# A change to a kernel

A Trainium2 kernel in raw Bass. Each change is traced through the code before it is run; then its result is given, and at the end why.

## The inputs

From the reference program:

~~~python
D_MODEL = 1024
BATCH = 1
SEQ = 256
DEPTH = 2
DEC_BATCH = 8
DEC_SEQ = 1
PAST_LEN = 1024
PAGE_SIZE = 128
N_A_LAYERS = DEPTH // 2
N_B_LAYERS = DEPTH - N_A_LAYERS
D_PLE = 256
D_FF = 2816
EPS = 1e-6
SSM_EXPAND = 2
D_INNER = SSM_EXPAND * D_MODEL
SSM_HEAD_DIM = 64
SSM_HEADS = D_INNER // SSM_HEAD_DIM
SSM_GROUPS = 8
HEADS_PER_GROUP = SSM_HEADS // SSM_GROUPS
D_STATE = 128
CONV_W = 4
CONV_DIM = D_INNER + 2 * SSM_GROUPS * D_STATE
SSD_CHUNK = 128
ATT_HEAD_DIM = 64
ATT_HEADS = D_MODEL // ATT_HEAD_DIM
ATT_KV_HEADS = 4
ATT_GROUP = ATT_HEADS // ATT_KV_HEADS
WINDOW = 128
Q_BLOCK = 128
ROPE_THETA = 10000.0
kernel_name = "yoco_mamba2_swa_sink_macaron_decoder_step"
F32 = jnp.float32
~~~

The reference program's inputs, by name, type and shape:

~~~text
x_prompt: float32 [1, 256, 1024]
x_sample: float32 [8, 1, 1024]
state_ssm: float32 [1, 8, 32, 64, 128]
state_conv: float32 [1, 8, 3, 4096]
cache_k: float32 [8, 128, 4, 64]
cache_v: float32 [8, 128, 4, 64]
p_prompt: float32 [2, 1, 256, 256]
p_sample: float32 [2, 8, 1, 256]
ffn1_norm: float32 [2, 1024]
ffn1_wi: float32 [2, 1024, 5632]
ffn1_wo: float32 [2, 2816, 1024]
mix_norm: float32 [2, 1024]
ffn2_norm: float32 [2, 1024]
ffn2_wi: float32 [2, 1024, 5632]
ffn2_wo: float32 [2, 2816, 1024]
ple_norm: float32 [2, 1024]
ple_gate: float32 [2, 1024, 1024]
ple_proj: float32 [2, 256, 1024]
ssm_in: float32 [1, 1024, 6176]
ssm_conv_w: float32 [1, 4, 4096]
ssm_conv_b: float32 [1, 4096]
ssm_dt_bias: float32 [1, 32]
ssm_a_log: float32 [1, 32]
ssm_d: float32 [1, 32]
ssm_norm: float32 [1, 2048]
ssm_out: float32 [1, 2048, 1024]
kv_norm: float32 [1024]
w_kv: float32 [1024, 512]
k_norm: float32 [64]
w_q: float32 [1, 1024, 1024]
q_norm: float32 [1, 64]
attn_sinks: float32 [1, 16]
w_o: float32 [1, 1024, 1024]
~~~

## The kernel

This version passes the check below. Parts that the changes do not touch are left out, as marked.

~~~python
from contextlib import ExitStack
import numpy as np
import concourse.bass as bass
from concourse import mybir
F32 = mybir.dt.float32
F32R = mybir.dt.float32r
ACT = mybir.ActivationFunctionType
ALU = mybir.AluOpType
AX = mybir.AxisListType
P = 128
D = 1024
KT = D // P
T = 256
SEQS = 8
N = T + SEQS
FT = 2816 // P
EPS = 1e-6
HEADS = 32
XT = 16
G = 8
CT = 32
WINDOW = 128
AH = 16
RING = 4
# ... lines 25 to 32 left out
A0, _a = {}, 0
for _name, _n in STAGES:
    A0[_name] = _a
# ... lines 36 to 42 left out
HREADY = {"f1o0": 0, "sout": FT, "f2o0": FT + XT, "f1o1": 2 * FT + XT, "o": 3 * FT + XT, "f2o1": 3 * FT + XT + 8}
HEAD_TILES, HEAD_BATCH = 10, 5
C_ID, C_TRI, C_ONE, C_BLK, C_ROT, C_COS, C_SIN, C_MASK = 0, 128, 256, 384, 512, 640, 640 + N, 640 + 2 * N
C_IND, C_SEL = C_MASK + 384, C_MASK + 388
C_EPS = C_SEL + G
C_WIN = C_EPS + 1
NC_ = C_WIN + 38
G_F1, G_MIX, G_F2, G_PLE, G_KV = 0, 16, 32, 48, 64
# ... lines 51 to 64 stand in the diff
                 y_out, ssm_p, conv_p, kv_p, ssm_s, conv_s, k_old, v_old, kv_new):
    dtx_rows = nc.dram_tensor("dtx_rows", (SEQS, XT * P), F32, kind="Internal").ap()
    with ExitStack() as ctx:
        def sb(name, shape, dt=F32):
            return ctx.enter_context(nc.sbuf_tensor(name, shape, dt))
        def sem(name):
            return ctx.enter_context(nc.semaphore(name))
# ... lines 72 to 78 left out
        with nc.sbuf_tensor("h0", [P, 4, XT * P], F32) as h0buf_:
            h0buf = [h0buf_[:, b, :] for b in range(4)]
        hh = sb("hh", [P, FT, N], F32R)
        hl = sb("hl", [P, FT, N], F32R)
        xact = sb("xact", [P, CT, N])
        with nc.sbuf_tensor("xh2", [P, KT, N], F32R) as xh2, nc.sbuf_tensor("xl2", [P, KT, N], F32R) as xl2:
            pass
        zs = sb("zs", [P, XT, N])
# ... lines 87 to 91 left out
        vs = sb("vs", [P, NV])
        avec = sb("avec", [P, 1])
        gsq = sb("gsq", [P, 2, N])
        small = sb("small", [P, 1024])
        bank = [ctx.enter_context(nc.psum_tensor(f"bank{b}", [P, 512], F32)) for b in range(8)]
        ident, tri, ones = cs[:, C_ID:C_ID + P], cs[:, C_TRI:C_TRI + P], cs[:, C_ONE:C_ONE + P]
        eps = cs[:, C_EPS:C_EPS + 1]
# ... lines 99 to 105 left out
        a_free = sem("a_free")
# ... lines 107 to 116 left out
        hh_ready = sem("hh_ready")
        hl_ready = sem("hl_ready")
# ... lines 119 to 125 left out
        dve_step = sem("dve_step")
# ... lines 127 to 134 left out
        dt_d_step = sem("dt_d_step")
        dt_a_step = sem("dt_a_step")
        dec_sum = sem("dec_sum")
        dec_act = sem("dec_act")
        pre_p = sem("pre_p")
        pre_d = sem("pre_d")
        pre_a = sem("pre_a")
# ... lines 142 to 144 left out
        h0_landed = [sem(f"h0_landed{b}") for b in range(4)]
        h0_used = sem("h0_used")
        y_dec = sem("y_dec")
# ... lines 148 to 159 left out
        z_silu = sem("z_silu")
        gated = sem("gated")
        gated_sq = sem("gated_sq")
        gated_sum = sem("gated_sum")
        gated_var = sem("gated_var")
        gated_std = sem("gated_std")
        gn_ready = sem("gn_ready")
        st_out = [sem("st_out0"), sem("st_out1")]
        conv_out = sem("conv_out")
# ... lines 169 to 190 left out
        s_max = sem("s_max")
        s_exp = sem("s_exp")
        s_prob = sem("s_prob")
        p_tr = sem("p_tr")
# ... lines 195 to 200 stand in the diff
        o_ = N
        dtT = [small[:, o_ + 32 * c:o_ + 32 * c + 32] for c in range(2)]
        o_ += 64
        da4 = [small[:, o_ + P * c:o_ + P * c + P] for c in range(2)]
        tok = sb("tok", [P, 2, 3, HEADS])
        da_bc = sb("da_bc", [P, SEQS, HEADS])
        da_d = sb("da_d", [P, XT, SEQS])
        dt_d = sb("dt_d", [P, XT, SEQS])
        dtx_d = sb("dtx_d", [P, XT, SEQS])
        bc_d = sb("bc_d", [P, G, SEQS])
        b_d = sb("b_d", [P, G, SEQS])
        c_d = sb("c_d", [P, G, SEQS])
        t1d = sb("t1d", [P, XT, SEQS])
        state = sb("state", [P, 2, 256])
        decraw = sb("decraw", [P, CT, SEQS])
        tail = sb("tail", [P, CT, 3])
        zf = zs[:, :, :].rearrange("p k n -> p (k n)")
        convs = zf[:, 8 * N:8 * N + 768].rearrange("p (k w s) -> p k w s", k=CT, w=3)
        dgl = zf[0:64, 12 * N:12 * N + 256].rearrange("p (s h) -> p s h", s=SEQS)
        cwork = zf[:, 13 * N:13 * N + 256].rearrange("p (k s) -> p k s", k=CT)
        csum = xact[:, :, T:N]
# ... lines 222 to 226 left out
        cum4 = hl[:, 17, 0:2 * P]
# ... lines 228 to 253 left out
        def link(eng, step, count, ins):
            count[0] += 1
            ins.then_inc(step, 1)
            eng.wait_ge(step, count[0])
# ... lines 258 to 278 left out
        def _(pe):
# ... lines 280 to 285 left out
            def unit_a(stage, i, j, b_wait=None, x_wait=False, rh=xh, rl=xl, kv_wait=False, banks=4):
                u, _, s = unit(U0[stage], i, j)
                out = bank[(A0[stage] + j) % banks]
                pe.wait_ge(lo_ready, u + 1)
                pe.wait_ge(a_free, A0[stage] + j + 4 * i + 5 - banks)
                if b_wait is not None:
                    pe.wait_ge(b_free, 8 * b_wait + (A0[stage] + j) % 4 + 1)
                for k in range(KT):
                    if x_wait:
                        pe.wait_ge(xl_ready, XREADY[stage] + k + 1)
                    if kv_wait:
                        pe.wait_ge(kvl_ready, k + 1)
                    mm = split_products(out[:, 0:N], s, k, rh[:, k, :], rl[:, k, :], k == 0, k == KT - 1)
                mm.then_inc(unit_used, 1)
# ... lines 300 to 343 left out
            def decode_scores(q, kp):
# ... lines 345 to 349 left out
                for b in range(2):
                    hs = slice(64 * b, 64 * b + 64)
                    c_ = 8 * q + 4 * kp
                    mm = pe.matmul(bank[b][:, c_:c_ + 4], kc[hs, kp, q, :], qf[hs, 4 * kp:4 * kp + 4, T + q], start=True, stop=True)
                if q == SEQS - 1 and kp == 1:
                    mm.then_inc(dec_p, 1)
            def decode_values(q):
                if q == 0:
                    pe.wait_ge(dec_d, 4)
                for kp in range(2):
                    for b in range(2):
                        c_ = 8 * q + 4 * kp
                        mm = pe.matmul(bank[0][64 * b:64 * b + 64, c_:c_ + 4], vc[:, q, 64 * (2 * kp + b):64 * (2 * kp + b) + 64],
# ... lines 363 to 386 left out
            def unit_b(stage, u, s, kt, where, order, first, hready):
# ... lines 388 to 391 left out
                for m in order:
# ... lines 393 to 396 left out
                    mm = split_products(bank[m][:, 0:N], s, m, rh, rl, first, False)
                mm.then_inc(unit_used, 1)
            def stage_b(stage, n, after):
# ... lines 400 to 412 left out
                for m in range(KT):
                    for j in (n - 2, n - 1):
                        mm = split_products(bank[m][:, 0:N], (U0[stage] + j) % RING, m, hh[:, j, :], hl[:, j, :], False, j == n - 1)
                    if m < KT - 1:
                        mm.then_inc(b_done, 1)
                mm.then_inc(unit_used, 2)
            def embed(stage, layer):
                pe.wait_ge(pl_ready, layer + 1)
                for j in range(2):
                    u, _, s = unit(U0[stage], 0, j)
                    pe.wait_ge(lo_ready, u + 1)
                    for m in range(4):
                        a = A0[stage] + 4 * j + m
                        pe.wait_ge(a_free, a + 1)
                        for k in range(2):
                            mm = split_products(bank[a % 4][:, 0:N], s, 2 * m + k, ph[:, k, :], pl[:, k, :], k == 0, k == 1)
                        mm.then_inc(unit_used if m == 3 else pj_done, 1)
            def chunk_in(k):
# ... lines 431 to 437 left out
                pe.transpose(bank[4][:, 384:512], xact[:, 2 * g + 1, r], ident).then_inc(ssd_in, 1)
# ... lines 439 to 441 left out
                pe.matmul(bank[5][:, 0:512], diffLg[k % 2], diffR[c], start=True, stop=False)
                pe.matmul(bank[5][:, 0:512], ident_r, mask_r.unsqueeze(1).to_broadcast([P, 4, P]), start=False, stop=True).then_inc(ssd_diff, 1)
            def chunk_out(k):
# ... lines 445 to 451 stand in the diff
                for h in range(4):
                    pe.matmul(yb[64 * (h % 2):64 * (h % 2) + 64, 256 * (h // 2) + 128 * c:256 * (h // 2) + 128 * c + 128],
                              xdt[k % 2][:, 64 * h:64 * h + 64], Dm[k % 2][:, 128 * h:128 * h + 128],
# ... lines 455 to 457 left out
                mm = pe.matmul(bank[3][:, 0:256], cbb[k % 2][:, 128:256], xte[k % 2], start=True, stop=True)
                if c == 1:
                    mm = pe.matmul(bank[3][:, 256:512], xact[:, 24 + g, 128:256], h1, start=True, stop=True)
                mm.then_inc(ssd_part, 1)
            def add_inter(g):
                pe.wait_ge(ssd_isc, g + 1)
                for n_ in range(2):
                    mm = pe.matmul(bank[6 + g % 2][:, 256 * n_ + 128:256 * n_ + 256], isc[:, 128 * n_:128 * n_ + 128], ident,
                                   start=False, stop=True, skip_group_check=True)
                mm.then_inc(ssd_tr, 1)
            def decode_state(q):
                pe.wait_ge(h0_landed[q % 4], 16 * (q // 4 + 1))
                for j in range(XT):
                    mm = pe.matmul(bank[2][:, 8 * j + q:8 * j + q + 1], h0buf[q % 4][:, 128 * j:128 * j + 128],
# ... lines 472 to 510 stand in the diff
                if 0 <= k < 2 * G:
                    chunk_in(k)
                if 0 <= k - 3 < 2 * G and k % 2 == 1:
                    add_inter((k - 3) // 2)
                if 0 <= k - 1 < 2 * G:
# ... lines 516 to 527 stand in the diff
            embed("pp0", 0)
            stage_b("f2o0", FT, "pg0")
            first_units_p("pg0", 2)
            ffn_in("f1i1", None, rh=xh2, rl=xl2)
            for j in range(4):
                unit_a("kv", 0, j, kv_wait=(j == 0))
            stage_b("f1o1", FT, "q")
            for t in range(HEAD_TILES + 6):
                if t < KT:
                    unit_a("q", 0, t, 3 if t < 4 else None, x_wait=(t == 0))
                if t == 0:
                    pe.wait_ge(b_free, 8 * 4)
                    for c in range(2):
                        for n_ in range(2):
                            mm = pe.transpose(bank[7][:, 256 * c + 128 * n_:256 * c + 128 * n_ + 128], vf[:, n_, 128 * c:128 * c + 128], ident)
                    mm.then_inc(v_tr, 1)
# ... lines 544 to 554 left out
            def scores(e):
                t, b = e // 2, e % 2
                hs = slice(64 * b, 64 * b + 64)
# ... lines 558 to 563 left out
                pe.matmul(bank[4 + b][:, 128:384], qf[hs, t, 128:256], k[:, 0:256], start=True, stop=True).then_inc(s_done, 1)
            def transposes(e):
# ... lines 566 to 568 left out
                for n_ in range(3):
                    mm = pe.transpose(bank[6 + e % 2][:, 128 * n_:128 * n_ + 128], sm[e % 3][:, 128 * n_:128 * n_ + 128], ident)
                mm.then_inc(p_tr, 1)
            def weighted_sum(e):
                t, b = e // 2, e % 2
                pe.wait_ge(p_read, e + 1)
                if t >= 2 and b == 0:
                    pe.wait_ge(hl_ready, HREADY["o"] + t - 1)
                ob = bank[2 + t % 2][64 * b:64 * b + 64, :]
                v_ = slice(64 * (2 * (t // 4) + b), 64 * (2 * (t // 4) + b) + 64)
                pe.matmul(ob[:, 0:128], vtok[:, 0, v_], pT_[e % 2][:, 0:128], start=True, stop=True)
                pe.matmul(ob[:, 128:256], vtok[:, 0, v_], pT_[e % 2][:, 128:256], start=True, stop=False)
                pe.matmul(ob[:, 128:256], vtok[:, 1, v_], pT_[e % 2][:, 256:384], start=False, stop=True).then_inc(pv_done, 1)
# ... lines 582 to 584 left out
            for e in range(AH + 3):
                if 0 <= e - 2 < AH:
                    transposes(e - 2)
                if 0 <= e - 3:
                    weighted_sum(e - 3)
# ... lines 590 to 596 stand in the diff
            stage_b("f2o1", FT, "pg1")
            first_units_p("pg1", 5)
        @block.scalar
        def _(act):
            steps = [0]
            def round_unit(u, q, s):
                act.wait_ge(raw_landed[s], q * 16 + 16)
                act.wait_ge(unit_used, u + 1)
                act.activation(whi[:, s, :], raw[:, s, :], ACT.Copy).then_inc(hi_ready, 1)
            def ahead(stage, i, j):
                if U0[stage] + RING + j < NU:
                    round_unit(*unit(U0[stage] + RING, i, j))
# ... lines 609 to 616 left out
            def high_x(m, gain, xh=xh):
                act.activation(xh[:, m, :], x[:, m, :], ACT.Copy, scale=vs[:, gain + m:gain + m + 1]).then_inc(xh_ready, 1)
            def square_x(m):
                act.activation(sq3[:, m, :], x[:, m, :], ACT.Square).then_inc(sq_ready, 1)
# ... lines 621 to 673 left out
            def split_p(layer):
                act.wait_ge(p_landed, 16 * (layer + 1))
                act.activation(ph[:, :, :], gsq[:, :, :], ACT.Copy).then_inc(ph_ready, 1)
            def head_square(n_, tile, a):
                act.wait_ge(a_free, a + 1 + 4)
                if n_ < 2:
                    act.wait_ge(hl_ready, HREADY["o"])
                else:
                    act.wait_ge(head_sum, n_ - 1)
                act.activation(aw[:, n_ % 2, :], tile, ACT.Square).then_inc(head_sq, 1)
            def head_root(batch):
# ... lines 685 to 687 left out
                act.activation(aw[0:20, 3, :], bank[5][0:20, 0:N], ACT.Sqrt, scale=1.0 / 64, bias=eps[0:20]).then_inc(head_std, 1)
# ... lines 689 to 697 left out
            ahead_all("f1o0", FT)
            split_x(G_MIX, 0, "f1o0", FT)
            ahead("sin", 0, 0)
            root("sin")
# ... lines 702 to 707 stand in the diff
                one = (lambda a: a[:, p, :]) if isinstance(i, int) else (lambda a: a[:, bass.ds(tile, 1), :].rearrange("p a n -> p (a n)"))
                act.activation(one(xact)[:, 0:T], xraw[:, p, 3:259], ACT.Identity, scale=cw3(i, p, tile), bias=cb(i, p, tile)).then_inc(conv_first, 1)
            def cw3(i, p, tile):
                c = V_CW + 3 * CT
                return vs[:, c + p:c + p + 1] if isinstance(i, int) else vs[:, bass.ds(tile + c, 1)]
            def cb(i, p, tile):
                return vs[:, V_CB + p:V_CB + p + 1] if isinstance(i, int) else vs[:, bass.ds(tile + V_CB, 1)]
            def conv_silu(i, p, tile):
                t_ = xact[:, p, 0:T] if isinstance(i, int) else xact[:, bass.ds(tile, 1), 0:T].rearrange("p a n -> p (a n)")
                act.activation(t_, t_, ACT.Silu).then_inc(conv_act, 1)
            def conv_body(i, j0):
                for p in range(4):
                    ahead("sin", *((0, j0 + p) if isinstance(i, int) else (i - 1, j0 + p)))
                    first = isinstance(i, int) and p == 0
                    if not first:
                        act.wait_ge(conv_sum, 3 * (i * 4) + 3 * p)
                    tap_last(i, p, i * 4 + p)
                    if not first:
                        conv_silu(i, p - 1, i * 4 + (p - 1))
            conv_body(0, 1)
            with act.Fori(1, CT // 4) as i:
                conv_body(i, 5)
            act.wait_ge(conv_sum, 3 * CT)
# ... lines 731 to 758 stand in the diff
                if 0 <= k < 2 * G:
                    if k + 1 < 2 * G:
                        select(k + 1)
                    act.wait_ge(ssd_diff, k + 1)
                    if k >= 2:
                        act.wait_ge(ssd_part, k - 1)
                    act.activation(Dm[k % 2], bank[5][:, 0:512], ACT.Exp).then_inc(ssd_exp, 1)
                if s_ in NORM_AT:
                    g = NORM_AT.index(s_)
# ... lines 768 to 786 stand in the diff
            act.wait_ge(gated_sum, 8)
            act.dma_start(gsq[:, :, :], pT[0]).then_inc(p_landed, 16)
            ffn_in("f2i0", "f2o0", 1, lambda: split_p(0))
# ... lines 790 to 794 left out
            def kv_high():
                for m in range(KT):
                    act.activation(xh[:, m, :], x[:, m, :], ACT.Copy, scale=vs[:, G_KV + m:G_KV + m + 1]).then_inc(kvh_ready, 1)
# ... lines 798 to 811 left out
            def decode_exp():
                act.wait_ge(dec_a_go, 1)
                act.activation(dP, dS, ACT.Exp, bias=dm[:, 1:2], accum_out=dm[:, 2:3])
                act.activation(dm[:, 3:4], dm[:, 1:2], ACT.Exp, bias=vs[:, V_SINKD:V_SINKD + 1]).then_inc(dec_a, 1)
# ... lines 816 to 847 left out
        def _(dve):
            steps = [0]
# ... lines 850 to 852 left out
            def ahead(stage, i, j):
                if U0[stage] + RING + j < NU:
                    low_unit(*unit(U0[stage] + RING, i, j))
# ... lines 856 to 884 left out
            def take(dst, stage, j, i=0, cols=slice(0, N), signal=True, banks=4):
                dve.wait_ge(unit_used, U0[stage] + j + 4 * i + 1 + RING)
                ins = dve.tensor_tensor(dst, bank[(A0[stage] + j) % banks][:, cols], rstd[:, cols], ALU.mult)
                return ins.then_inc(a_free, 1) if signal else ins
# ... lines 889 to 988 left out
            t_, e_, m_, r_, s_, s2_, a_ = (zs[0:64, k, :] for k in range(7))
# ... lines 990 to 992 left out
            dve.wait_ge(unit_used, U0["sin"] + 1 + RING)
            dve.tensor_tensor(t_, bank[A0["sin"] % 4][0:64, 0:N], rstd[0:64, :], ALU.mult).then_inc(a_free, 1)
            dve.wait_ge(a_free, A0["sin"] + 1 + 4)
# ... lines 996 to 1001 left out
            dt_step(dve.tensor_tensor(s_, e_, r_, ALU.mult))
            dt_step(dve.tensor_tensor(s2_, s_, s_, ALU.mult))
            dt_step(dve.tensor_scalar(a_, s2_, 1.0 / 17, None, ALU.mult))
            for k in (15, 13, 11, 9, 7, 5, 3):
                dt_step(dve.scalar_tensor_tensor(out=a_, in0=a_, scalar=1.0 / k, in1=s2_, op0=ALU.add, op1=ALU.mult))
            dt_step(dve.scalar_tensor_tensor(out=a_, in0=a_, scalar=1.0, in1=s_, op0=ALU.add, op1=ALU.mult))
            dt_step(dve.scalar_tensor_tensor(out=a_, in0=a_, scalar=2.0, in1=m_, op0=ALU.mult, op1=ALU.add))
# ... lines 1009 to 1014 stand in the diff
                    i_ = i - 1
                    dst = decraw[:, bass.ds(tile, 1), :].rearrange("p a n -> p (a n)")
                else:
                    i_ = 0
                    dst = decraw[:, tile, :]
                take(xraw[:, p, 3:259], "sin", j, i_, slice(0, T), signal=False).then_inc(conv_raw, 1)
                take(dst, "sin", j, i_, slice(T, N))
            def conv_taps(i, p):
                tile = p if i is None else i * 4 + p
                fixed = i is None or isinstance(i, int)
                xr = xraw[:, p % 4, :]
                out = xact[:, tile, 0:T] if fixed else xact[:, bass.ds(tile, 1), 0:T].rearrange("p a n -> p (a n)")
                tl = tail[:, tile, :] if fixed else tail[:, bass.ds(tile, 1), :].rearrange("p a n -> p (a n)")
                dve.wait_ge(conv_first, tile + 1)
                dve.tensor_copy(tl, xr[:, T:T + 3])
                for k in range(3):
                    w = vs[:, V_CW + CT * k + tile:V_CW + CT * k + tile + 1] if fixed else vs[:, bass.ds(tile + (V_CW + CT * k), 1)]
                    if k > 0:
                        dve.wait_ge(conv_sum, tile * 3 + k)
                    dve.scalar_tensor_tensor(out=out, in0=xr[:, k:k + T], scalar=w, in1=out, op0=ALU.mult, op1=ALU.add).then_inc(conv_sum, 1)
            def conv_body(i, j0):
                for p in range(4):
                    conv_in(i, p, j0 + p)
                    if p > 0 or not isinstance(i, int):
# ... lines 1039 to 1087 stand in the diff
                ind = lambda n0, n1: cs[n0:n1, C_IND:C_IND + 4].unsqueeze(2).to_broadcast([n1 - n0, 4, P])
                cum_ = cum4[:, P * c:P * c + P].bitcast(F32)
                dve.tensor_tensor(R[0:64], cum_[0:64].unsqueeze(1).to_broadcast([64, 4, P]), ind(0, 64), ALU.mult)
                dve.tensor_copy(R[64:128], ind(64, 128))
# ... lines 1092 to 1110 stand in the diff
                link(dve, dve_step, steps, dve.tensor_tensor(t1d[:, :, :], bank[2][:, 0:128].rearrange("p (k s) -> p k s", k=XT), da_d[:, :, :], ALU.mult))
                link(dve, dve_step, steps, dve.tensor_tensor(dt_d[:, :, :].rearrange("p (g t) s -> p g t s", g=G), bc_d[:, :, :].unsqueeze(2).to_broadcast([P, G, 2, SEQS]),
                                                             dtx_d[:, :, :].rearrange("p (g t) s -> p g t s", g=G), ALU.mult))
                link(dve, dve_step, steps, dve.tensor_tensor(t1d[:, :, :], t1d[:, :, :], dt_d[:, :, :], ALU.add))
                xd = xact[:, 0:XT, T:N]
                link(dve, dve_step, steps, dve.tensor_tensor(xd, xd, vs[:, V_D:V_D + XT].unsqueeze(2).to_broadcast([P, XT, SEQS]), ALU.mult))
                dve.tensor_tensor(xd, xd, t1d[:, :, :], ALU.add).then_inc(y_dec, 1)
# ... lines 1118 to 1121 left out
            def chunk_in(k):
# ... lines 1123 to 1130 left out
                dve.tensor_tensor(by_head(xte[k % 2]), by_head(bank[4][:, 256:512]), heads(tok[:, c, 1, 4 * g:4 * g + 4]), ALU.mult).then_inc(ssd_read, 1)
            def carry(k):
# ... lines 1133 to 1139 left out
                dve.tensor_tensor(by_head(isc), by_head(bank[3][:, 256:512]), heads(tok[:, 1, 0, 4 * g:4 * g + 4]), ALU.mult).then_inc(ssd_isc, 1)
# ... lines 1141 to 1143 left out
                dve.tensor_tensor(state[:, g % 2, :], h1, bank[3][:, 0:256], ALU.add).then_inc(ssd_carry, 1)
            def decay(k):
                dve.wait_ge(ssd_exp, k + 1)
                dve.wait_ge(ssd_read, k + 1)
                dve.tensor_tensor(by_head(Dm[k % 2]), by_head(Dm[k % 2]), cbb[k % 2][:, 0:128].unsqueeze(1).to_broadcast([P, 4, P]), ALU.mult).then_inc(ssd_mm, 1)
            def finish(g):
                dve.wait_ge(ssd_tr, g + 1)
                for n_ in range(2):
                    xt_ = xact[:, 2 * g + n_, 0:T]
                    ins = dve.scalar_tensor_tensor(out=xt_, in0=xt_, scalar=vs[:, V_D + 2 * g + n_:V_D + 2 * g + n_ + 1],
                                                   in1=bank[6 + g % 2][:, 256 * n_:256 * n_ + 256], op0=ALU.mult, op1=ALU.add)
# ... lines 1155 to 1170 stand in the diff
                if 0 <= k - 3 < 2 * G and k % 2 == 1:
                    finish((k - 3) // 2)
                if 0 <= k < 2 * G:
# ... lines 1174 to 1189 stand in the diff
                    ins.then_inc(dtx_row, 1)
            ahead_all("sout", XT)
            add_b("sout", XT, 1.0, G_F2, "f2i0")
            ffn_in("f2i0", "f2o0", 1, lambda: low_p(0))
# ... lines 1194 to 1222 left out
            def decode_step(n_):
# ... lines 1224 to 1239 left out
                else:
                    for b in range(2):
                        hs = slice(64 * b, 64 * b + 64)
# ... lines 1243 to 1245 left out
                        ins = dve.tensor_tensor(o32[hs].rearrange("p (k i) s -> p s k i", k=2), od3,
# ... lines 1247 to 1271 left out
            for e in range(AH + 4):
# ... lines 1273 to 1289 left out
                if e >= 5 and e % 2 == 1:
                    t = (e - 5) // 2
                    dve.wait_ge(hh_ready, HREADY["o"] + t + 1)
                    dve.tensor_tensor(hl[:, t, 0:T], bank[2 + t % 2][:, 0:T], hh[:, t, 0:T].bitcast(F32), ALU.subtract).then_inc(hl_ready, 1)
# ... lines 1294 to 1301 left out
        def _(pool):
            steps = [0]
            def add_squares(stage):
# ... lines 1305 to 1308 left out
                pool.tensor_tensor(two(0), two(0), two(2), ALU.add).then_inc(sq_pair, 1)
                pool.wait_ge(sq_ready, first + 8)
                pool.tensor_tensor(two(4), two(4), two(6), ALU.add).then_inc(sq_pair, 1)
                pool.wait_ge(sq_pair, n + 2)
                pool.tensor_tensor(two(0), two(0), two(4), ALU.add).then_inc(sq_pair, 1)
                pool.wait_ge(sq_pair, n + 3)
                pool.tensor_tensor(sq3[:, 0, :], sq3[:, 0, :], sq3[:, 1, :], ALU.add).then_inc(sq_pair, 1)
# ... lines 1316 to 1318 left out
            add_squares("sin")
            pool.wait_ge(sums_done, 2)
            for q in range(4):
                pool.dma_start(h0buf[q], ssm0[q]).then_inc(h0_landed[q], 16)
            pool.wait_ge(dec_sum, 1)
            pool.wait_ge(conv_sum, 3 * CT)
            pool.dma_start(conv_p, tail[:, :, :]).then_inc(conv_out, 16)
            pool.dma_start(conv_s[:, :, 0:2, :], convs[:, :, 1:3, :]).then_inc(conv_out, 16)
            pool.dma_start(conv_s[:, :, 2, :], decraw[:, :, :]).then_inc(conv_out, 16)
            for q in range(4, SEQS):
                pool.wait_ge(h0_used, q - 3)
                pool.dma_start(h0buf[q % 4], ssm0[q]).then_inc(h0_landed[q % 4], 16)
            for g in range(G):
                pool.wait_ge(ssd_carry, 2 * g + 2)
                pool.dma_start(ssm_p[:, 256 * g:256 * g + 256], state[:, g % 2, :]).then_inc(st_out[g % 2], 16)
            pool.wait_ge(dtx_row, 1)
            pool.dma_start(dtx_rows, dtxt).then_inc(dtx_out, 16)
            pool.wait_ge(dtx_out, 16)
            pool.wait_ge(pre_a, 3)
            pool.wait_ge(ssd_y, G)
            for q in range(SEQS):
                if q > 0:
                    pool.wait_ge(late_out, 16 * q)
                pool.dma_start(lateA, ssm0[q]).then_inc(late_in[0], 16)
                pool.dma_start(lateB, dtx_rows[q:q + 1, :].to_broadcast([P, XT * P])).then_inc(late_in[1], 16)
# ... lines 1344 to 1352 left out
            pool.wait_ge(gn_ready, XT)
# ... lines 1354 to 1362 left out
            pool.dma_start(kv_new[0], kf[:, :, T:N]).then_inc(kv_out, 16)
            pool.dma_start(kv_new[1], vf[:, :, T:N]).then_inc(kv_out, 16)
# ... lines 1365 to 1435 left out
    ssm0 = a["state_ssm"][0].transpose(0, 3, 1, 2).reshape(SEQS, P, XT * P)
# ... lines 1437 to 1444 left out
    ins = {k: nc.dram_tensor(k, v_.shape, mybir.dt.from_np(v_.dtype), kind="ExternalInput").ap() for k, v_ in arrays.items()}
# ... lines 1446 to 1463 left out
~~~

## The check

Each version is built for the chip and then run in the instruction-level simulator with its race detector on. The run must end, and the outputs must be finite and agree with the reference within bounds. A version can fail by a data race, a semaphore race, a deadlock, NaN or inf, wrong values, a read of memory that it has not written, or a refusal by the build. The simulator fills memory that was never written with NaN and refuses most reads of bytes that still belong to an earlier tile.

## Change 1, to the kernel above

~~~diff
--- before.py
+++ after.py
@@ -51,14 +51,15 @@
 V_CW, V_CB, V_D, V_NG, V_ALOG, V_DTB, V_KN, V_QN, V_SINKD, V_SINK = 72, 200, 232, 248, 264, 265, 266, 267, 268, 269
 NV = 269 + AH
 DT_STEPS = 18
-CHUNK0 = 3
-H0_AT = 2
-NORM_AT = [11, 12, 13, 14, 16, 17, 19, 21]
+CHUNK0 = 1
+H0_AT = 9
+NORM_AT = [12, 13, 14, 15, 16, 17, 18, 19]
 ROOT_AFTER = {1: (0, 2), 3: (2, 4), 5: (4, 6), 6: (6, 7), 7: (7, 8)}
-APPLY_AT = [13, 14, 15, 16, 18, 19, 20, 21]
-Z_AT = list(range(12)) + [15, 16, 17, 18]
-SILU_AT = {9: (0, 8), 16: (8, 12), 19: (12, 16)}
-SLOTS = NORM_AT[-1] + 1
+APPLY_AT = [14, 15, 16, 17, 18, 19, 20, 20]
+Z_AT = list(range(12)) + [13, 14, 15, 16]
+SILU_AT = {9: (0, 8), 15: (8, 12), 17: (12, 16)}
+DEC_AT = 17
+SLOTS = 21
 def unit(base, i, j):
     return base + j + 4 * i, (base + j) // RING + i, (base + j) % RING
 def trunk_kernel(nc, weights, xT, pT, cst, vec, convst, ssm0, kcT, vc_in, ck, cv,
@@ -195,6 +196,9 @@
         p_read = sem("p_read")
         dec_o = sem("dec_o")
         dec_l = sem("dec_l")
+        dn_d = sem("dn_d")
+        dn_a = sem("dn_a")
+        dn_p = sem("dn_p")
         pv_done = sem("pv_done")
         block = ctx.enter_context(nc.Block())
         dd = small[0:64, 0:N]
@@ -445,7 +449,7 @@
                 g, c = k // 2, k % 2
                 yb = bank[6 + g % 2]
                 pe.wait_ge(ssd_mm, k + 1)
-                if k == 0:
+                if k == 2:
                     pe.wait_ge(pre_d, 6)
                 if g >= 2 and c == 0:
                     pe.wait_ge(ssd_y, g - 1)
@@ -472,39 +476,41 @@
                                    c_d[:, j // 2, q:q + 1], start=True, stop=True)
                 mm.then_inc(h0_used, 1)
             def norm_sums(g):
+                if g == 0:
+                    pe.wait_ge(pre_d, 6)
                 pe.wait_ge(gated_sq, g + 1)
                 if g > 0:
                     pe.wait_ge(gated_var, g)
-                pe.matmul(bank[2][:, 0:N], ones, gsq[:, 0, :], start=True, stop=False)
-                pe.matmul(bank[2][:, 0:N], ones, gsq[:, 1, :], start=False, stop=True).then_inc(gated_sum, 1)
+                pe.matmul(bank[1][:, 0:T], ones, gsq[:, 0, 0:T], start=True, stop=False)
+                pe.matmul(bank[1][:, 0:T], ones, gsq[:, 1, 0:T], start=False, stop=True).then_inc(gated_sum, 1)
             ffn_in("f1i0", None)
             stage_b("f1o0", FT, "sin")
             first_units("sin", 5, 0)
+            pe.wait_ge(dt_d_step, DT_STEPS)
+            pe.transpose(bank[4][:, 0:64], dd[:, 0:128], ident[0:64, 0:64])
+            pe.transpose(bank[4][:, 64:128], dd[:, 128:256], ident[0:64, 0:64]).then_inc(pre_p, 1)
+            pe.wait_ge(pre_d, 1)
+            for c in range(2):
+                dta = da4[c][:, 0:HEADS]
+                pe.matmul(bank[5][:, 64 * c:64 * c + 32], tri, dta, start=True, stop=True)
+                pe.matmul(bank[5][:, 64 * c + 32:64 * c + 64], ones, dta, start=True, stop=True)
+                mm = pe.matmul(bank[6][:, 128 * c:128 * c + 128], da4[c], tri, start=True, stop=True)
+            mm.then_inc(pre_p, 1)
             with pe.Fori(0, 7) as i:
                 for j in range(5, 9):
                     unit_a("sin", i, j)
             def z_unit(s_):
                 if s_ in Z_AT:
-                    unit_a("sin", 0, 33 + Z_AT.index(s_), banks=2)
-            pe.transpose(bank[4][:, 0:64], dd[:, 0:128], ident[0:64, 0:64])
-            pe.transpose(bank[4][:, 64:128], dd[:, 128:256], ident[0:64, 0:64]).then_inc(pre_p, 1)
-            z_unit(0)
-            pe.wait_ge(pre_d, 1)
-            for c in range(2):
-                dta = da4[c][:, 0:HEADS]
-                pe.matmul(bank[5][:, 64 * c:64 * c + 32], tri, dta, start=True, stop=True)
-                pe.matmul(bank[5][:, 64 * c + 32:64 * c + 64], ones, dta, start=True, stop=True)
-                mm = pe.matmul(bank[2][:, 128 * c:128 * c + 128], da4[c], tri, start=True, stop=True)
-            mm.then_inc(pre_p, 1)
-            z_unit(1)
-            pe.wait_ge(pre_d, 3)
-            pe.wait_ge(a_free, A0["sin"] + 33 + 4)
-            pe.matmul(bank[7][:, 0:256], ones[32:64, :], dgl[32:64], start=True, stop=True)
-            pe.matmul(bank[6][:, 0:256], ones[0:32, :], dgl[0:32], start=True, stop=True)
-            pe.matmul(bank[3][:, 0:64], ones, bc_d[:, :, :], start=True, stop=True).then_inc(pre_p, 1)
-            pe.wait_ge(pre_d, 5)
-            for s_ in range(2, SLOTS):
+                    unit_a("sin", 0, 33 + Z_AT.index(s_), banks=1)
+            for s_ in range(SLOTS):
                 z_unit(s_)
+                if s_ == 3:
+                    pe.wait_ge(pre_d, 5)
+                    pe.matmul(bank[7][:, 0:256], ones[32:64, :], dgl[32:64], start=True, stop=True)
+                    pe.matmul(bank[2][:, 0:256], ones[0:32, :], dgl[0:32], start=True, stop=True)
+                    pe.matmul(bank[1][:, 0:64], ones, bc_d[:, :, :], start=True, stop=True).then_inc(pre_p, 1)
+                if s_ == H0_AT:
+                    pe.wait_ge(pre_d, 6)
                 if 0 <= s_ - H0_AT < SEQS:
                     decode_state(s_ - H0_AT)
                 k = s_ - CHUNK0
@@ -516,12 +522,18 @@
                     chunk_out(k - 1)
                 if s_ in NORM_AT:
                     norm_sums(NORM_AT.index(s_))
-                if s_ == SLOTS - 2:
+                if s_ == DEC_AT + 1:
+                    pe.wait_ge(dn_a, 1)
+                    sq_ = t1d[:, :, :].rearrange("p (g t) s -> p g t s", g=G)
+                    pe.matmul(bank[2][:, 0:64], ones, sq_[:, :, 0, :], start=True, stop=False)
+                    pe.matmul(bank[2][:, 0:64], ones, sq_[:, :, 1, :], start=False, stop=True).then_inc(dn_p, 1)
+                if s_ == SLOTS - 1:
                     pe.wait_ge(ssd_y, G)
                     for j in range(XT):
                         mm = pe.transpose(bank[3 + j // 4][0:SEQS, 128 * (j % 4):128 * (j % 4) + 128], dtx_d[:, j, :], ident)
                     mm.then_inc(dtx_tr, 1)
             pe.wait_ge(gated_var, G)
+            pe.wait_ge(dec_l, 1)
             pe.wait_ge(dtx_row, 1)
             stage_b("sout", XT, "f2i0")
             ffn_in("f2i0", 1)
@@ -590,7 +602,7 @@
                 if e + 2 < AH:
                     scores(e + 2)
                 decode_step(e)
-            pe.wait_ge(dec_l, 1)
+            pe.wait_ge(dec_l, 2)
             stage_b("o", 8, "f2i1")
             ffn_in("f2i1", 4)
             embed("pp1", 1)
@@ -702,6 +714,10 @@
             act.activation(avec[0:32, :], vs[0:32, V_ALOG:V_ALOG + 1], ACT.Exp).then_inc(dt_a_step, 1)
             act.wait_ge(dt_d_step, 2)
             act.activation(zs[0:64, 1, :], zs[0:64, 1, :], ACT.Exp).then_inc(dt_a_step, 1)
+            act.wait_ge(pre_p, 2)
+            act.activation(cum4, bank[6][:, 0:256], ACT.Copy).then_inc(pre_a, 1)
+            act.wait_ge(pre_d, 2)
+            act.activation(tok[:, :, :, :], tok[:, :, :, :], ACT.Exp).then_inc(pre_a, 1)
             act.preload_act_table(ACT.Silu)
             def tap_last(i, p, tile):
                 act.wait_ge(conv_raw, tile + 1)
@@ -731,28 +747,23 @@
             act.activation(xact[:, CT - 1, 0:T], xact[:, CT - 1, 0:T], ACT.Silu).then_inc(conv_act, 1)
             act.wait_ge(dec_sum, 1)
             act.activation(csum, csum, ACT.Silu).then_inc(dec_act, 1)
-            ahead("sin", 0, 33)
-            act.wait_ge(pre_p, 2)
-            act.activation(cum4, bank[2][:, 0:256], ACT.Copy).then_inc(pre_a, 1)
-            act.wait_ge(pre_d, 4)
-            act.activation(tok[:, :, :, :], tok[:, :, :, :], ACT.Exp).then_inc(pre_a, 1)
-            ahead("sin", 0, 34)
             def select(k):
                 g, c = k // 2, k % 2
                 if k >= 2:
                     act.wait_ge(ssd_diff, k - 1)
                 act.activation(diffLg[k % 2], diffL[c].bitcast(F32), ACT.Copy, scale=cs[:, C_SEL + g:C_SEL + g + 1]).then_inc(ssd_sel, 1)
-            act.wait_ge(pre_d, 5)
+            act.wait_ge(pre_d, 3)
             select(0)
-            act.wait_ge(pre_d, 6)
-            act.activation(da_d[:, :, :], da_d[:, :, :], ACT.Exp)
-            act.activation(da_bc[:, :, :], da_bc[:, :, :], ACT.Exp).then_inc(pre_a, 1)
             def zsilu(t0, t1):
                 act.wait_ge(a_free, A0["sin"] + 33 + t1 + 4)
                 act.activation(zs[:, t0:t1, :], zs[:, t0:t1, :], ACT.Silu).then_inc(z_silu, 1)
-            for s_ in range(2, SLOTS):
+            for s_ in range(SLOTS):
                 if s_ in Z_AT:
                     ahead("sin", 0, 33 + Z_AT.index(s_))
+                if s_ == 4:
+                    act.wait_ge(pre_d, 6)
+                    act.activation(da_d[:, :, :], da_d[:, :, :], ACT.Exp)
+                    act.activation(da_bc[:, :, :], da_bc[:, :, :], ACT.Exp).then_inc(pre_a, 1)
                 if s_ in SILU_AT:
                     zsilu(*SILU_AT[s_])
                 k = s_ - CHUNK0
@@ -768,19 +779,27 @@
                     act.wait_ge(gated, g + 1)
                     if g > 0:
                         act.wait_ge(gated_sum, g)
-                    act.activation(gsq[:, :, :], zs[:, 2 * g:2 * g + 2, :], ACT.Square).then_inc(gated_sq, 1)
+                    act.activation(gsq[:, :, 0:T], zs[:, 2 * g:2 * g + 2, 0:T], ACT.Square).then_inc(gated_sq, 1)
                     act.wait_ge(gated_sum, g + 1)
-                    act.activation(xact[:, 2 * g, :], bank[2][:, 0:N], ACT.Identity, scale=1.0 / 256, bias=eps).then_inc(gated_var, 1)
+                    act.activation(xact[:, 2 * g, 0:T], bank[1][:, 0:T], ACT.Identity, scale=1.0 / 256, bias=eps).then_inc(gated_var, 1)
                     if g in ROOT_AFTER:
                         g0, g1 = ROOT_AFTER[g]
                         act.wait_ge(gated_var, g + 1)
-                        v_ = xact[:, 2 * g0:2 * g1 - 1:2, :]
+                        v_ = xact[:, 2 * g0:2 * g1 - 1:2, 0:T]
                         act.activation(v_, v_, ACT.Sqrt).then_inc(gated_std, 1)
-                if s_ in APPLY_AT:
-                    g = APPLY_AT.index(s_)
+                for g in [g for g in range(G) if APPLY_AT[g] == s_]:
                     for t in (2 * g, 2 * g + 1):
                         act.wait_ge(gn_ready, t + 1)
-                        act.activation(hh[:, t, :], zs[:, t, :], ACT.Copy).then_inc(hh_ready, 1)
+                        act.activation(hh[:, t, 0:T], zs[:, t, 0:T], ACT.Copy).then_inc(hh_ready, 1)
+                if s_ == DEC_AT + 1:
+                    act.wait_ge(dn_d, 1)
+                    act.activation(t1d[:, :, :], zs[:, :, T:N], ACT.Square).then_inc(dn_a, 1)
+                if s_ == DEC_AT + 2:
+                    act.wait_ge(dn_p, 1)
+                    act.activation(c_d[:, :, :], bank[2][:, 0:64], ACT.Sqrt, scale=1.0 / 256, bias=eps).then_inc(dn_a, 1)
+                if s_ == DEC_AT + 3:
+                    act.wait_ge(dn_d, 2)
+                    act.activation(hh[:, 0:XT, T:N], zs[:, :, T:N], ACT.Copy).then_inc(dn_a, 1)
             ahead_all("sout", XT)
             act.wait_ge(dtx_out, 16)
             split_x(G_F2, 1, "sout", XT)
@@ -1009,6 +1028,16 @@
             link(dve, dve_step, steps, dve.tensor_scalar(avec[0:32, :], avec[0:32, :], -1.0, None, ALU.mult))
             dt_step(dve.tensor_scalar(dd, a_, avec[0:64, :], None, ALU.mult))
             assert n_dt[0] == DT_STEPS
+            dve.wait_ge(pre_p, 1)
+            for c in range(2):
+                dve.tensor_copy(dtT[c], bank[4][:, 64 * c + 32:64 * c + 64])
+                ins = dve.tensor_copy(da4[c].rearrange("p (k h) -> p k h", k=4), bank[4][:, 64 * c:64 * c + 32].unsqueeze(1).to_broadcast([P, 4, HEADS]))
+            ins.then_inc(pre_d, 1)
+            dve.wait_ge(pre_p, 2)
+            cum_ps = bank[5][:, 0:128].rearrange("p (c k h) -> p c k h", c=2, k=2)
+            dve.tensor_copy(tok[:, :, 0, :], cum_ps[:, :, 0, :])
+            link(dve, dve_step, steps, dve.tensor_copy(tok[:, :, 2, :], cum_ps[:, :, 1, :]))
+            dve.tensor_tensor(tok[:, :, 1, :], tok[:, :, 2, :], tok[:, :, 0, :], ALU.subtract).then_inc(pre_d, 1)
             def conv_in(i, p, j):
                 tile = i * 4 + p
                 if not isinstance(i, int):
@@ -1039,49 +1068,11 @@
                         conv_taps(i, p - 1)
                     ahead("sin", *((0, j0 + p) if isinstance(i, int) else (i - 1, j0 + p)))
             conv_body(0, 1)
-            with dve.Fori(1, CT // 4) as i:
-                conv_body(i, 5)
-            conv_taps(None, CT - 1)
-            dve.wait_ge(pre_p, 1)
-            for c in range(2):
-                dve.tensor_copy(dtT[c], bank[4][:, 64 * c + 32:64 * c + 64])
-                ins = dve.tensor_copy(da4[c].rearrange("p (k h) -> p k h", k=4), bank[4][:, 64 * c:64 * c + 32].unsqueeze(1).to_broadcast([P, 4, HEADS]))
-            ins.then_inc(pre_d, 1)
-            for k in (0, 32):
-                ins = dve.tensor_tensor(dgl[k:k + 32], ident[k:k + 32, k:k + 32].unsqueeze(1).to_broadcast([32, SEQS, HEADS]),
-                                        dd[k:k + 32, T:N].unsqueeze(2).to_broadcast([32, SEQS, HEADS]), ALU.mult)
-            ins.then_inc(pre_d, 1)
-            cw_ = lambda k: vs[:, V_CW + CT * k:V_CW + CT * k + CT].unsqueeze(2).to_broadcast([P, CT, SEQS])
-            link(dve, dve_step, steps, dve.tensor_tensor(csum, decraw[:, :, :], cw_(3), ALU.mult))
-            link(dve, dve_step, steps, dve.tensor_tensor(csum, csum, vs[:, V_CB:V_CB + CT].unsqueeze(2).to_broadcast([P, CT, SEQS]), ALU.add))
-            for k in range(3):
-                link(dve, dve_step, steps, dve.tensor_tensor(cwork, convs[:, :, k, :], cw_(k), ALU.mult))
-                ins = dve.tensor_tensor(csum, csum, cwork, ALU.add)
-                if k < 2:
-                    link(dve, dve_step, steps, ins)
-            ins.then_inc(dec_sum, 1)
-            def z_take(s_):
-                if s_ == 8:
-                    dve.wait_ge(conv_out, 48)
-                if s_ in Z_AT:
-                    t = Z_AT.index(s_)
-                    take(zs[:, t, :], "sin", 33 + t, banks=2)
-                    ahead("sin", 0, 33 + t)
-            z_take(0)
-            dve.wait_ge(dec_act, 1)
-            dve.tensor_copy(b_d[:, :, :], xact[:, 16:24, T:N])
-            link(dve, dve_step, steps, dve.tensor_copy(c_d[:, :, :], xact[:, 24:32, T:N]))
-            dve.tensor_tensor(bc_d[:, :, :], b_d[:, :, :], c_d[:, :, :], ALU.mult).then_inc(pre_d, 1)
-            dve.wait_ge(pre_p, 2)
-            cum_ps = bank[5][:, 0:128].rearrange("p (c k h) -> p c k h", c=2, k=2)
-            dve.tensor_copy(tok[:, :, 0, :], cum_ps[:, :, 0, :])
-            link(dve, dve_step, steps, dve.tensor_copy(tok[:, :, 2, :], cum_ps[:, :, 1, :]))
-            dve.tensor_tensor(tok[:, :, 1, :], tok[:, :, 2, :], tok[:, :, 0, :], ALU.subtract).then_inc(pre_d, 1)
             dve.tensor_copy(ident_r, ident)
             dve.tensor_scalar(mask_r, tri, -1.0, 1e30, ALU.add, ALU.mult)
             dve.wait_ge(pre_a, 1)
             for k in (32, 96):
-                ins = dve.tensor_tensor(cum4[k:k + 32], bank[2][k:k + 32, 0:256], cum4[k:k + 32].bitcast(F32), ALU.subtract)
+                ins = dve.tensor_tensor(cum4[k:k + 32], bank[6][k:k + 32, 0:256], cum4[k:k + 32].bitcast(F32), ALU.subtract)
             link(dve, dve_step, steps, ins)
             for c in range(2):
                 R = diffR[c].rearrange("p (k l) -> p k l", k=4)
@@ -1092,19 +1083,48 @@
                 dve.tensor_copy(diffL[c][0:64], ones[0:64])
                 ins = dve.tensor_scalar(diffL[c][64:128], cum_[64:128], -1.0, None, ALU.mult)
             ins.then_inc(pre_d, 1)
-            z_take(1)
             dve.wait_ge(pre_a, 2)
             dve.tensor_tensor(tok[:, :, 1, :], tok[:, :, 1, :], small[:, N:N + 64].rearrange("p (c h) -> p c h", c=2), ALU.mult).then_inc(tok_ready, 1)
-            dve.wait_ge(pre_p, 3)
-            for b in range(2):
-                hs = slice(64 * b, 64 * b + 64)
-                spread = lambda ps: ps[hs, 0:256].rearrange("p (s k b) -> p b k s", s=SEQS, b=2)[:, b]
-                dve.tensor_copy(da_d[hs, :, :], spread(bank[6]))
-                ins = dve.tensor_copy(dt_d[hs, :, :], spread(bank[7]))
-            link(dve, dve_step, steps, ins)
-            dve.tensor_tensor(dtx_d[:, :, :], xact[:, 0:16, T:N], dt_d[:, :, :], ALU.mult)
-            dve.tensor_copy(bc_d[:, :, :], bank[3][:, 0:64])
-            dve.tensor_copy(da_bc[:, :, :], bank[6][:, 0:256]).then_inc(pre_d, 1)
+            with dve.Fori(1, CT // 4) as i:
+                conv_body(i, 5)
+            conv_taps(None, CT - 1)
+            def decode_conv():
+                cw_ = lambda k: vs[:, V_CW + CT * k:V_CW + CT * k + CT].unsqueeze(2).to_broadcast([P, CT, SEQS])
+                link(dve, dve_step, steps, dve.tensor_tensor(csum, decraw[:, :, :], cw_(3), ALU.mult))
+                link(dve, dve_step, steps, dve.tensor_tensor(csum, csum, vs[:, V_CB:V_CB + CT].unsqueeze(2).to_broadcast([P, CT, SEQS]), ALU.add))
+                for k in range(3):
+                    link(dve, dve_step, steps, dve.tensor_tensor(cwork, convs[:, :, k, :], cw_(k), ALU.mult))
+                    ins = dve.tensor_tensor(csum, csum, cwork, ALU.add)
+                    if k < 2:
+                        link(dve, dve_step, steps, ins)
+                ins.then_inc(dec_sum, 1)
+                for k in (0, 32):
+                    ins = dve.tensor_tensor(dgl[k:k + 32], ident[k:k + 32, k:k + 32].unsqueeze(1).to_broadcast([32, SEQS, HEADS]),
+                                            dd[k:k + 32, T:N].unsqueeze(2).to_broadcast([32, SEQS, HEADS]), ALU.mult)
+                ins.then_inc(pre_d, 1)
+            def decode_bc():
+                dve.wait_ge(dec_act, 1)
+                dve.tensor_copy(b_d[:, :, :], xact[:, 16:24, T:N])
+                link(dve, dve_step, steps, dve.tensor_copy(c_d[:, :, :], xact[:, 24:32, T:N]))
+                dve.tensor_tensor(bc_d[:, :, :], b_d[:, :, :], c_d[:, :, :], ALU.mult).then_inc(pre_d, 1)
+            def decode_spread():
+                dve.wait_ge(pre_p, 3)
+                for b in range(2):
+                    hs = slice(64 * b, 64 * b + 64)
+                    spread = lambda ps: ps[hs, 0:256].rearrange("p (s k b) -> p b k s", s=SEQS, b=2)[:, b]
+                    dve.tensor_copy(da_d[hs, :, :], spread(bank[2]))
+                    ins = dve.tensor_copy(dt_d[hs, :, :], spread(bank[7]))
+                link(dve, dve_step, steps, ins)
+                dve.tensor_tensor(dtx_d[:, :, :], xact[:, 0:16, T:N], dt_d[:, :, :], ALU.mult)
+                dve.tensor_copy(bc_d[:, :, :], bank[1][:, 0:64])
+                dve.tensor_copy(da_bc[:, :, :], bank[2][:, 0:256]).then_inc(pre_d, 1)
+            def z_take(s_):
+                if s_ == 7:
+                    dve.wait_ge(conv_out, 48)
+                if s_ in Z_AT:
+                    t = Z_AT.index(s_)
+                    take(zs[:, t, :], "sin", 33 + t, banks=1)
+                    ahead("sin", 0, 33 + t)
             def decode_y():
                 dve.wait_ge(h0_used, 8)
                 dve.wait_ge(pre_a, 3)
@@ -1155,16 +1175,14 @@
                 ins.then_inc(ssd_y, 1)
             def low_z(t):
                 dve.wait_ge(hh_ready, HREADY["sout"] + t + 1)
-                dve.tensor_tensor(hl[:, t, :], zs[:, t, :], hh[:, t, :].bitcast(F32), ALU.subtract).then_inc(hl_ready, 1)
-            for s_ in range(2, SLOTS):
+                dve.tensor_tensor(hl[:, t, 0:T], zs[:, t, 0:T], hh[:, t, 0:T].bitcast(F32), ALU.subtract).then_inc(hl_ready, 1)
+            for s_ in range(SLOTS):
                 z_take(s_)
-                if s_ == H0_AT + SEQS:
-                    decode_y()
                 if s_ in NORM_AT:
                     g = NORM_AT.index(s_)
                     dve.wait_ge(z_silu, 1 + (g > 3) + (g > 5))
                     dve.wait_ge(ssd_y, g + 1)
-                    dve.tensor_tensor(zs[:, 2 * g:2 * g + 2, :], zs[:, 2 * g:2 * g + 2, :], xact[:, 2 * g:2 * g + 2, :], ALU.mult).then_inc(gated, 1)
+                    dve.tensor_tensor(zs[:, 2 * g:2 * g + 2, 0:T], zs[:, 2 * g:2 * g + 2, 0:T], xact[:, 2 * g:2 * g + 2, 0:T], ALU.mult).then_inc(gated, 1)
                 k = s_ - CHUNK0
                 if 0 <= k < 2 * G:
                     chunk_in(k)
@@ -1174,16 +1192,34 @@
                     decay(k)
                 if 0 <= k - 1 < 2 * G:
                     carry(k - 1)
-                if s_ in APPLY_AT:
-                    g = APPLY_AT.index(s_)
+                if s_ == 0:
+                    decode_conv()
+                if s_ == 1:
+                    decode_bc()
+                if s_ == 3:
+                    decode_spread()
+                if s_ == DEC_AT:
+                    decode_y()
+                    dve.wait_ge(y_dec, 1)
+                    dve.wait_ge(z_silu, 3)
+                    dve.tensor_tensor(zs[:, :, T:N], zs[:, :, T:N], xact[:, 0:XT, T:N], ALU.mult).then_inc(dn_d, 1)
+                for g in [g for g in range(G) if APPLY_AT[g] == s_]:
                     dve.wait_ge(gated_std, [g >= g0 for g0, _ in ROOT_AFTER.values()].count(True))
-                    link(dve, dve_step, steps, dve.reciprocal(xact[:, 2 * g, :], xact[:, 2 * g, :]))
+                    link(dve, dve_step, steps, dve.reciprocal(xact[:, 2 * g, 0:T], xact[:, 2 * g, 0:T]))
                     for t in (2 * g, 2 * g + 1):
-                        dve.scalar_tensor_tensor(out=zs[:, t, :], in0=zs[:, t, :], scalar=vs[:, V_NG + t:V_NG + t + 1],
-                                                 in1=xact[:, 2 * g, :], op0=ALU.mult, op1=ALU.mult).then_inc(gn_ready, 1)
+                        dve.scalar_tensor_tensor(out=zs[:, t, 0:T], in0=zs[:, t, 0:T], scalar=vs[:, V_NG + t:V_NG + t + 1],
+                                                 in1=xact[:, 2 * g, 0:T], op0=ALU.mult, op1=ALU.mult).then_inc(gn_ready, 1)
                     low_z(2 * g)
                     low_z(2 * g + 1)
-                if s_ == SLOTS - 2:
+                if s_ == SLOTS - 1:
+                    zd = zs[:, :, T:N]
+                    dve.wait_ge(dn_a, 2)
+                    link(dve, dve_step, steps, dve.reciprocal(c_d[:, :, :], c_d[:, :, :]))
+                    link(dve, dve_step, steps, dve.tensor_tensor(zd, zd, vs[:, V_NG:V_NG + XT].unsqueeze(2).to_broadcast([P, XT, SEQS]), ALU.mult))
+                    zg = zd.rearrange("p (g t) s -> p g t s", g=G)
+                    dve.tensor_tensor(zg, zg, c_d[:, :, :].unsqueeze(2).to_broadcast([P, G, 2, SEQS]), ALU.mult).then_inc(dn_d, 1)
+                    dve.wait_ge(dn_a, 3)
+                    dve.tensor_tensor(hl[:, 0:XT, T:N], zd, hh[:, 0:XT, T:N].bitcast(F32), ALU.subtract).then_inc(dec_l, 1)
                     dve.wait_ge(dtx_tr, 1)
                     for n_ in range(4):
                         ins = dve.tensor_copy(dtxt[:, 512 * n_:512 * n_ + 512], bank[3 + n_][0:SEQS, :])
~~~

### Trace

1. Inventory, in diff order.
 - Constants: `CHUNK0` 3→1, `H0_AT` 2→9, `NORM_AT` 12..19, `APPLY_AT` 14..20, `Z_AT`, `SILU_AT`, new `DEC_AT = 17`, `SLOTS = 21`.
 - New semaphores `dn_d`, `dn_a`, `dn_p`.
 - PE: `pre_d` 6 wait moves to chunk 2; `norm_sums` goes to bank 1, prefill columns only; dt transposes and cumulative sums move ahead of the Fori (banks 4, 5, 6); z units use bank 0 only; decode broadcasts at slot 3 (banks 7, 2, 1); decode norm sums in bank 2; `dec_l` waits 1 and 2.
 - ACT: `cum4` and `tok` work moves before the convolution; `da_d`/`da_bc` Exp at slot 4; norm, apply and root limited to 0:T; decode norm at slots 18 to 20.
 - DVE: the same moves, with functions `decode_conv`, `decode_bc`, `decode_spread`; `decode_y` at slot 17; decode low halves at slot 20.

2. `pre_d` numbering. New increments in DVE order: da4 (1), tok subtraction (2), diffL (3), dgl in `decode_conv` (4), bc_d (5), spread (6). Waiters: PE 1 before the sums, ACT 2 before the tok Exp, ACT 3 before `select(0)`, PE 5 at slot 3, PE 6 at `H0_AT`, `norm_sums(0)` and chunk 2, ACT 6 at slot 4. All match. `pre_a` is cum4 (1), tok (2), da (3); waits 1, 2, 3 match.

3. Does the early PE block deadlock? PE needs `dt_d_step` 18, produced by DVE from unit 0 with ACT's two `dt_a_step` increments, all before the new waits on those engines. PE then waits `pre_d` 1; DVE has waited only `pre_p` 1. ACT waits `pre_p` 2 before `conv_body(0, 1)`, and PE reaches it with no unit beyond the first five. No cycle.

4. Banks 4, 5, 6 early. Banks 5 and 6 last held `f1o0` sums. `dd` is computed from a `sin` unit whose products need every k tile of x, so the add that read those banks is behind it. `first_units` itself is left out. Later, bank 4 is read before `pre_d` 1, bank 5 before `pre_d` 2, bank 6 before `pre_d` 3, and `select(0)` follows `pre_d` 3.

5. Bank 0 for z, with banks 1 and 2 elsewhere. `unit_a` waits `A0 + j + 5 - 1`; for j = 33 that is `A0+37`, which is all 33 earlier takes plus the offset 4. So banks 1, 2, 3 are drained at slot 0. At slot 3 the broadcasts fill banks 7, 2, 1; `decode_spread` reads all three before `pre_d` 6. Bank 7 is next written by chunk_out(2), where `if k == 2:` waits 6; bank 2 by `decode_state(0)` and bank 1 by `norm_sums(0)`, both behind 6.

6. zs overlays. convs occupies words 8N..8N+768, so tiles 8 to 10; tile 8 is taken at slot 8, after `dve.wait_ge(conv_out, 48)` at slot 7. dgl is tile 12, taken at slot 13, after `pre_p` 3. cwork is tile 13, taken at slot 14; its uses are at slot 0 on the same engine, with `dec_sum` and `dec_act` behind them. These close.

7. Slot timing. `finish(g)` is at slot 2g+4: 4, 14 (g=5), 18 (g=7). NORM slots 12, 17, 19 come after. z tiles 12..15 are taken by slot 16 and silu'd at 17; NORM g=6 is at 18. In slot 20 ACT applies groups 6 and 7 before `act.wait_ge(dn_d, 2)`, and DVE sets `dn_d` 2 after its two groups. No circular wait there.

8. Now h0buf, whose reading moved. `with nc.sbuf_tensor("h0", [P, 4, XT * P], F32) as h0buf_:` closes before `hh = sb(...)` and `hl = sb(...)`. The same construction places xh2/xl2 (together 16 896 B) on zs, which is exactly 16 896 B. So h0 overlays hh and the start of hl. Sizes per partition: h0 is 4·2048·4 = 32 768 B; hh is 22·264·4 = 23 232 B. The last 9 536 B of h0 fall on hl, tiles 0 to 9.
 In words: buffer 0 is 0..2047, buffer 1 2048..4095, buffer 2 4096..6143, buffer 3 6144..8191. hl starts at 5808. hl tile 0 columns 0..255 are words 5808..6063, in buffer 2 at offset 1712; tile 1 is words 6072..6327, across buffers 2 and 3; tile 2 onward is in buffer 3.

9. When are those buffers read? `decode_state(s_ - H0_AT)` puts q = 0..7 at slots 9..16. Buffer 0's last read is q=4 at slot 13, buffer 1's q=5 at 14, buffer 2's q=6 at 15, buffer 3's q=7 at 16. The reads of `h0buf[q % 4][:, 128*j:...]` with j = 13..15 cover offset 1712 onward.
 Formerly the last read was slot 9, with the first apply at slot 13. Now APPLY begins at slot 14: ACT writes hh tiles 0, 1 and DVE `low_z(0)`, `low_z(1)` write `hl[:, t, 0:T]`.

10. Is the hh write safe? Group 0 apply needs `gated_std` 1, from `gated_var` 2, from `gated_sum` 2, issued by PE at slot 13 after decode_state(4). Buffer 0 is finished, and hh tiles 0, 1 lie in it. This part closes.

11. Is the hl write safe? `low_z(0)` waits only `hh_ready`; behind it are gn_ready, gated_std 1 and PE slot 13. decode_state(6) is PE slot 15. Does DVE slot 14 meet a later PE wait? Its chunk_in, decay and carry concern k = 13 and 12, PE slots up to 14. In the other direction, PE at slot 15 before decode_state(6) runs `z_unit(15)`, which needs the z take made at the start of DVE slot 14, and `h0_landed`. Neither names `hl_ready`. `h0_used` is waited on by DVE only in `decode_y`, slot 17.
 So the DVE write of hl tile 0 and the PE read of the same words for q=6 have no order. The Trainium skill says the engines run in parallel and synchronize only through semaphores.

12. Further cases. The Pool DMA of q=6 into buffer 2 waits `h0_used` 3 (slot 11) and q=7 into buffer 3 waits `h0_used` 4. At slot 15 `low_z(2)`, `low_z(3)` write buffer 3 words, read by PE for q=7 at slot 16. If the PE read comes second, values also change.

13. Weighing: the semaphore numbering, banks and zs overlays close. The hl tiles 0 to 3 over h0 buffers 2 and 3 stay open, with an unordered pair on every schedule, so a race report is expected before any value comparison. Wrong values are the second possibility, since the state product is damaged if the PE read comes second. Lines 72 to 78 are left out, but the scoped allocation shows the overlay.

Verdict before the run: it fails with a data race (chance of passing: 7 in 100).

### Result

The version deadlocked.

~~~text
DeadlockException: Deadlock detected!
simulate(): machine quiescent with 23 timeline(s) still parked — deadlock:
  core 0 I-1022: parked on SemWait { wait: SyncWait { sync_type: semaphore, id: 154, ant_name: Some("ssd_sel"), wait_mode: sem_ge_imm, wait_value: Some(1), wait_reg: None }, receive_overhead_ns: 29 }
  core 0 I-5712: parked on SemWait { wait: SyncWait { sync_type: semaphore, id: 138, ant_name: Some("dec_sum"), wait_mode: sem_ge_imm, wait_value: Some(1), wait_reg: None }, receive_overhead_ns: 8 }
  core 0 I-7442: parked on SemWait { wait: SyncWait { sync_type: semaphore, id: 104, ant_name: Some("hi_ready"), wait_mode: sem_ge_imm, wait_value: Some(104), wait_reg: None }, receive_overhead_ns: 7 }
[cut]
~~~

## Trying a fix

`hi_ready` 104 is DVE's wait: slot 0 calls `z_take(0)`, whose `ahead("sin", 0, 33)` needs ACT's rounding of unit 66+4+33, likely counting 44+22 units before `sin`. ACT reaches that `ahead` only after `dec_sum` 1, raised by `decode_conv()`, which the change put later in DVE's slot 0. PE's `ssd_sel` 1 follows ACT. So `decode_conv()` must precede the slot loop. Another circular wait is likely behind it: Pool stores states only after `h0_used` 4, with `H0_AT = 9` at PE slot 12, while carry(5), DVE slot 7, likely waits `st_out[0]` and chunk_out(6), PE slot 8, that carry. `H0_AT = 4` gives `h0_used` 4 earlier in slot 7, stays behind slot 3's broadcasts, and ends the h0 reads before step 11's hl writes.

~~~diff
--- before.py
+++ after.py
@@ -53,5 +53,5 @@
 DT_STEPS = 18
 CHUNK0 = 1
-H0_AT = 9
+H0_AT = 4
 NORM_AT = [12, 13, 14, 15, 16, 17, 18, 19]
 ROOT_AFTER = {1: (0, 2), 3: (2, 4), 5: (4, 6), 6: (6, 7), 7: (7, 8)}
@@ -1177,4 +1177,5 @@
                 dve.wait_ge(hh_ready, HREADY["sout"] + t + 1)
                 dve.tensor_tensor(hl[:, t, 0:T], zs[:, t, 0:T], hh[:, t, 0:T].bitcast(F32), ALU.subtract).then_inc(hl_ready, 1)
+            decode_conv()
             for s_ in range(SLOTS):
                 z_take(s_)
@@ -1193,6 +1194,4 @@
                 if 0 <= k - 1 < 2 * G:
                     carry(k - 1)
-                if s_ == 0:
-                    decode_conv()
                 if s_ == 1:
                     decode_bc()
~~~

`dec_sum` no longer depends on ACT's slot 0, so ACT can round unit 103 and DVE can pass `hi_ready` 104. State products run at slots 4 to 11, behind `pre_d` 6, whose DVE producers need only PE work up to slot 3. hl is then first written after PE's slot 13. The risk left is the early `diffR`, `ident_r` and `mask_r` writes, whose placement is left out, and the unseen `carry` waits. Chance of passing: 66 in 100.

The patched version passed the check.

The run bears out the first cycle and its cure. `H0_AT = 4` was not tested alone, and the second cycle is a guess at left-out `carry` and `chunk_out` lines. "hl is then first written" is too wide: `cum4`, in hl tile 17, is written earlier; tiles 0 to 9 are meant. The decode convolution goes back before the z take, and the late state products are given up. `decode_conv()` need not precede the slot loop, as the try says: first place in slot 0 gives the same order, and ACT's first `ahead` before its `dec_sum` wait would also break the first cycle. The lines of `low_unit`, where DVE waits for `hi_ready`, are left out; the message gives the wait and its count. The patched version was not run on a chip.

## Why change 1 failed

A wait can be met only if the engine that must signal it can reach that signal without first needing what stands behind the wait. The rule comes from the code. Before the change, DVE summed the decode convolution before its first z take. The cycle needs no timing, so a chip would hang as well (not run); the Trainium skill's page on debugging hangs lists unsatisfiable semaphore waits as a cause.

The trace in hindsight. No step followed ACT and DVE into slot 0. Step 2 matched `pre_d` and `pre_a` counts, and step 3 tested only the early PE block for a cycle. Step 6 came to the spot, "its uses are at slot 0 on the same engine, with `dec_sum` and `dec_act` behind them", but assumed `dec_sum` would be reached.

Step 13 is wrong to expect a race report: DVE stops in slot 0, and the apply at slot 14 is never reached. Step 12 named Pool's `h0_used` waits but did not see that they stand before the `ssm_p` DMAs, while `H0_AT = 9` delays the first `h0_used` to slot 9.

The overlap of steps 8 to 12 is a separate hazard, which the failing run never reached. In the patched version the last h0 read is at PE slot 11, and the first apply waits for sums that PE issues at slot 13, so the low halves at slot 14 come after it. No run had the late reads without the deadlock, so that race was not seen.

To carry over. When work that increments a semaphore moves behind another wait, write out in program order the engines that signal and wait for it, including the weight prefetch waits, and check that no chain of waits in front of the signal leads back to that signal.
